# A change to a kernel

A Trainium2 kernel in raw Bass. Each change is traced through the code before it is run; then its result is given, and at the end why.

## The inputs

From the reference program:

~~~python
D_MODEL = 1024
BATCH = 1
SEQ = 256
DEPTH = 2
GRID_W = 64
N_BRANCH = 4
BRANCH_W = 256
HEAD_DIM = 64
ATT_HEADS = 4
ATT_KV_HEADS = 2
ATT_BLOCK = 128
ROPE_THETA = 10000.0
QK_EPS = 1e-6
RW_HEADS = 4
RW_DECAY_LORA = 64
RW_A_LORA = 64
RW_G_LORA = 128
RW_GN_EPS = 64e-5
RW_SIZES = (BRANCH_W, BRANCH_W, BRANCH_W, RW_DECAY_LORA, RW_DECAY_LORA, RW_A_LORA, RW_G_LORA)
RW_COLS = sum(RW_SIZES)
S5_GROUP = 16
S5_GROUPS = BRANCH_W // S5_GROUP
S5_STATE = 64
ML_HEADS = 4
ML_CHUNK = 64
ML_CONV_W = 5
IN_SIZES = (ATT_HEADS * HEAD_DIM, ATT_KV_HEADS * HEAD_DIM, ATT_KV_HEADS * HEAD_DIM, RW_COLS, BRANCH_W,
            2 * BRANCH_W, BRANCH_W, 2 * ML_HEADS, 2 * ML_HEADS, BRANCH_W)
IN_COLS = sum(IN_SIZES)
D_FF = 2816
N_EXPERTS = 8
TOP_K = 2
D_FF_EXPERT = 3584
N_DENSE = (DEPTH + 1) // 2
N_MOE = DEPTH // 2
ALPHA = (2 * DEPTH) ** 0.25
BETA = (8 * DEPTH) ** -0.25
LN_EPS = 1e-5
kernel_name = 'hybrid_gated_parallel_encoder'
~~~

The reference program's inputs, by name, type and shape:

~~~text
x: float32 [1, 256, 1024]
w_in: float32 [2, 1024, 2896]
b_in: float32 [2, 2896]
att_gq: float32 [2, 64]
att_gk: float32 [2, 64]
rw_mix: float32 [2, 2, 1088]
rw_w0: float32 [2, 2, 256]
rw_w2: float32 [2, 2, 64, 256]
rw_a0: float32 [2, 256]
rw_a2: float32 [2, 64, 256]
rw_g2: float32 [2, 128, 256]
rw_kk: float32 [2, 256]
rw_ka: float32 [2, 256]
rw_rk: float32 [2, 4, 64]
rw_ln_g: float32 [2, 256]
rw_ln_b: float32 [2, 256]
s5_lam_re: float32 [2, 2, 16, 64]
s5_lam_im: float32 [2, 2, 16, 64]
s5_log_dt: float32 [2, 2, 16]
s5_b_re: float32 [2, 16, 64, 16]
s5_b_im: float32 [2, 16, 64, 16]
s5_c_re: float32 [2, 2, 16, 16, 64]
s5_c_im: float32 [2, 2, 16, 16, 64]
s5_d: float32 [2, 256]
s5_glu_w: float32 [2, 256, 256]
s5_glu_b: float32 [2, 256]
ml_conv_w: float32 [2, 5, 512]
ml_conv_b: float32 [2, 512]
ml_ib: float32 [2, 2, 4]
ml_fb: float32 [2, 2, 4]
w_gate: float32 [2, 4, 1024, 1024]
b_gate: float32 [2, 4, 1024]
w_branch: float32 [2, 4, 256, 1024]
w_out: float32 [2, 1024, 1024]
ln1_g: float32 [2, 1024]
ln1_b: float32 [2, 1024]
ffn_w1: float32 [1, 1024, 2816]
ffn_w3: float32 [1, 1024, 2816]
ffn_w2: float32 [1, 2816, 1024]
moe_router: float32 [1, 1024, 8]
moe_w1: float32 [1, 8, 1024, 3584]
moe_w3: float32 [1, 8, 1024, 3584]
moe_w2: float32 [1, 8, 3584, 1024]
ln2_g: float32 [2, 1024]
ln2_b: float32 [2, 1024]
~~~

## The kernel

This version passes the check below. Parts that the changes do not touch are left out, as marked.

~~~python
from contextlib import ExitStack
import numpy as np
import concourse.bass as bass
from concourse import mybir
from concourse.alu_op_type import AluOpType as ALU
F32 = mybir.dt.float32
I32 = mybir.dt.int32
U32 = mybir.dt.uint32
ACT = mybir.ActivationFunctionType
AX = mybir.AxisListType.X
P = 128
T = 256
TT = T // P
D = 1024
# ... lines 15 to 18 left out
HD = 64
CH = 64
NCH = T // CH
# ... lines 22 to 26 left out
CAP = 88
# ... lines 28 to 45 left out
PV = {}
# ... lines 47 to 90 left out
        for lev in range(6):
# ... lines 92 to 114 left out
def encoder(nc, A):
    with ExitStack() as ctx:
        def sb(name, shape, dt=F32):
            return ctx.enter_context(nc.sbuf_tensor(name, shape, dt))
        def sem(name):
            return ctx.enter_context(nc.semaphore(name))
        banks = [ctx.enter_context(nc.psum_tensor(f"bank{i}", [P, 512], F32)) for i in range(8)]
        RB = 6
        ring = sb("ring", [P, RING, UNIT])
        x_tok = sb("x_tok", [P, TT, D])
# ... lines 125 to 150 left out
        def V(name, k=0, n=1):
            at, _ = PV[name]
# ... lines 153 to 156 left out
        ident = C("ident")
        EPS6, EPSG, EPSL, HALFPI = (C("eps", k, 1) for k in range(4))
        S = {n: sem(n) for n in (
            "bank_filled", "act_freed", "dve_freed", "act_step", "dve_step", "pool_step", "x_loaded", "ident_loaded", "cst_loaded", "pv_loaded", "pm_loaded", "pv2_loaded", "pm2_loaded",
            "lnp_loaded", "ln_cols_loaded", "xT_ready", "xT_ready_dve", "p_ready", "pads_zeroed", "unit_used", "stored",
            "at_qg", "at_sq", "at_rs", "at_qr", "at_v", "at_max", "at_exp", "at_p", "at_pT", "at_done",
            "rw_params", "rw_scaled", "rw_shift", "rw_th", "rw_tg", "rw_sg", "rw_ta", "rw_tw", "rw_gate", "rw_kk",
            "rw_sq", "rw_ss", "rw_bonus", "rw_V", "rw_cum", "rw_exp", "rw_feat", "rw_tok", "rw_M", "rw_CT", "rw_P",
# ... lines 165 to 178 left out
        issued = {}
        def inc(ins, name):
            issued[name] = issued.get(name, 0) + 1
            return ins.then_inc(S[name], 1)
        def stepper(eng, own):
            def step(ins, name=None, hold=True):
                name = name or own
                inc(ins, name)
                if hold:
                    eng.wait_ge(S[name], issued[name])
# ... lines 189 to 193 left out
        def add_unit(key, src, shape):
# ... lines 195 to 197 left out
            dst = slot(u)[:, 0:n].rearrange(f"p ({' '.join(names)}) -> p {' '.join(names)}",
                                            **dict(zip(names, shape)))
            units[key] = u
            stream.append((key, src, dst))
        first_ff = {}
        for L in range(DEPTH):
            for k, (j, n) in enumerate(IN_UNITS):
                add_unit(("in", L, k), A["w_in"][L, j:j + n].rearrange("n p c -> p n c"), (n, D))
            for br, k in MERGE_UNITS:
                if k < 4:
                    add_unit(("gate", L, br, k),
                             A["w_gate"][L, 8 * br + 2 * k:8 * br + 2 * k + 2].rearrange("n p c -> p n c"), (2, D))
                else:
                    add_unit(("branch", L, br), A["w_branch"][L, br], (2, D))
# ... lines 212 to 216 left out
                    add_unit(("ff", s), A["ffn"][s].unsqueeze(1), (1, UNIT))
        def slot_uses(u):
            return u // RING + 1
        def unit_wait(pe, key):
            u = units[key]
# ... lines 222 to 227 stand in the diff
        at_qg, at_sq, at_rs = area(0, 3, T), area(768, 3, T), area(1536, 3, T)
        at_t, at_qr = area(2304, 3, T), area(3072, 3, T)
        at_v = area(3840, TT, P)
        at_p, at_pT = area(4096, 4, TT, T), area(6144, 4, TT, T)
        rw_sh = area(0, 9, T)
        rw_a, rw_gate, rw_kk, rw_kp = (area(2304 + 512 * k, 2, T) for k in range(4))
        rw_cin, rw_cex = area(4352, 4, T), area(5376, 4, T)
        rw_AR = area(6400, 4, NCH, 2, CH)
        rw_BT, rw_KT = area(8448, 4, T), area(9472, 4, T)
        rw_tot, rw_etot = area(10496, 4, NCH), area(10512, 4, NCH)
        rw_Bt, rw_Kt, rw_Vt = area(10528, 4, NCH, HD), area(11552, 4, NCH, HD), area(12576, 2, NCH, HD)
        rw_MM = area(13088, 4, NCH, 4, CH)
        rw_X, rw_XT = area(17184, 16, CH), area(18208, 16, CH)
        rw_P = rw_cin.rearrange("p a b -> p (a b)").rearrange("p (m c) -> p m c", m=16)
        rw_CT = rw_cex.rearrange("p a b -> p (a b)").rearrange("p (m c) -> p m c", m=16)
        rw_S2 = area(4352, 2, 4, HD)
        rw_Z, rw_U, rw_T = area(4864, 4, HD), area(5120, 4, HD), area(5376, 4, HD)
        rw_Y = area(8448, 2, T)
# ... lines 246 to 267 left out
        merged = x_tok.rearrange("p a d -> p (a d)").rearrange("p (k t) -> p k t", k=KT)
        gate_old = proj[:, 0:14, :].rearrange("p a b -> p (a b)")[:, 0:7 * 512].rearrange("p (c n) -> p c n", c=7)
        def gate_chunk(br, k):
            if br == 2:
                return merged[:, 2 * k:2 * k + 2, :].rearrange("p a b -> p (a b)")
            if br == 1:
# ... lines 274 to 276 left out
            if br:
                return gate_old[:, k + 2, :]
            return gate_old[:, 6, :] if k == 2 else brT[:, 2, :, :].rearrange("p a b -> p (a b)")
        def gates_done(L, br, k):
            return 16 * L + GATES.index((br, k)) + 1
        def sums_done(L, br, k):
            return 16 * L + 4 * BRANCHES.index(br) + k + 1
        extra = [area(UNIT * k, UNIT) for k in range(EX_RING - RING)]
        ln_gb = area(9216, 2, D)
        ln_bs, ln_mv, ln_rstd = area(11264, TT, 2, 6), area(11288, TT, 2), area(11292, TT)
# ... lines 287 to 295 left out
        nine = [area(16676 + 20 * k, TT, NE + 2) for k in range(3)]
        rank9, choice9, weight9 = (a[:, :, 0:NE + 1] for a in nine)
        def resid(doubled):
            return C("resid", P * doubled, P)
        XT_READY = ("xT_ready", "xT_ready_dve")
# ... lines 301 to 308 stand in the diff
        BLOCKS = EX_STEPS // EX_RING
        HIDDEN_BANK, HIDDEN_LAST = (0, 1, 0, 1, 0, 1, 4), (3, 3, 2, 2, 2, 2, 7)
        ACTIVE_H = ff_h.rearrange("p a b -> p (a b)")[:, 0:EX_RING * CAP].rearrange("p (a b) -> p a b", a=EX_RING)
        ex_slot, ex_loaded = [], []
        for m in range(EX_RING):
            if m < len(extra):
                ex_slot.append(extra[m])
                ex_loaded.append((extra_loaded[m], 0))
            else:
                u = first_ff[1] + m - len(extra)
                ex_slot.append(slot(u))
                ex_loaded.append((slot_loaded[u % RING], slot_uses(u) - 1))
        @block.tensor
        def _(pe):
            def open_bank(name, release):
                n = len(jobs)
                if n >= RB:
                    pe.wait_ge(S[jobs[n - RB][0]], jobs[n - RB][1])
# ... lines 327 to 335 stand in the diff
            def transposed_x(call, ready):
                b = []
                for tt in range(TT):
                    ready(tt)
                    for g in range(4):
                        if tt == 0:
                            b.append(open_bank(("xT", call, g), XT_READY[g % 2]))
                        for k in range(2):
                            last = nc.tensor.transpose(b[g][:, k * T + tt * P:k * T + (tt + 1) * P],
                                                       x_tok[:, tt, (2 * g + k) * P:(2 * g + k + 1) * P], ident)
                        if tt == TT - 1:
                            fill(last)
            def residual(bank, tt, hf, doubled):
                for q in range(4):
                    last = mm(bank[:, q * P:(q + 1) * P], xT[:, 4 * hf + q, tt * P:(tt + 1) * P], resid(doubled),
                              start=(q == 0), stop=False, skip_group_check=True)
                return last
            def project(L):
                j = 0
                for k, (j0, n) in enumerate(IN_UNITS):
                    w = unit_wait(pe, ("in", L, k))
                    for i in range(n):
# ... lines 358 to 367 left out
                        if i == n - 1:
                            if not bank_full:
                                inc(last, "unit_used")
                            unit_ends(("in", L, k), "bank_filled" if bank_full else "unit_used")
                        if bank_full and j // 2 == S5_BU_AT:
                            s5_inputs(L)
                        if bank_full and j // 2 in S5_READ_AT:
                            s5_read(L, S5_READ_AT[j // 2])
# ... lines 376 to 393 left out
            def attention(L):
# ... lines 395 to 403 left out
                for n in range(4):
                    pe.wait_ge(S["at_p"], 4 * L + n + 1)
                    b = open_bank(("pT", L, n), "at_pT")
                    for st in range(2):
                        for tt in range(TT):
                            last = nc.tensor.transpose(b[:, st * T + tt * P:st * T + (tt + 1) * P],
                                                       at_p[:, n, tt, st * P:(st + 1) * P], ident)
# ... lines 411 to 422 left out
            def rwkv(L):
# ... lines 424 to 436 left out
                for q in range(2):
                    b = open_bank(("rwV", L, q), "rw_V")
                    for ch in range(NCH):
                        for h in (0, 64):
                            last = mm(b[h:h + 64, ch * 64:(ch + 1) * 64], rw_sh[h:h + 64, 4 + q, ch * CH:(ch + 1) * CH],
                                      ident[h:h + 64, h:h + 64], start=True, stop=True)
# ... lines 443 to 450 left out
                fill(last)
                gate(L, 0, 0)
                pe.wait_ge(S["rw_bonus"], L + 1)
                b = open_bank(("rwb", L), "dve_freed")
                fill(mm(b[:, :], C("sum64"), rw_bonus_in(), start=True, stop=True))
# ... lines 456 to 469 stand in the diff
                        for c in range(2):
                            ch = 2 * cp + c
                            for k, src in enumerate((rw_BT, rw_KT)):
                                for h in (0, 64):
                                    last = mm(b[h:h + 64, (2 * c + k) * P:(2 * c + k + 1) * P],
                                              src[h:h + 64, dp, ch * CH:(ch + 1) * CH],
                                              rw_AR[h:h + 64, dp, ch, :, :].rearrange("p a b -> p (a b)"),
# ... lines 477 to 482 stand in the diff
                        ml_rows(L)
                    for d in range(2):
                        n = 12 * L + 2 * lev + d
                        pe.wait_ge(S["rw_CT"], n + 1)
                        if lev:
                            pe.wait_ge(S["rw_X"], 10 * L + 2 * (lev - 1) + d + 1)
                        b = open_bank(("rwP", L, lev, d), "rw_P" if lev else "rw_X")
                        for m in range(8):
                            for h in (0, 64):
                                x = rw_X[h:h + 64, 8 * d + m, :] if lev else ident[h:h + 64, h:h + 64]
# ... lines 493 to 495 left out
                    for d in range(2):
                        if lev == 0:
                            continue
                        n = 12 * L + 2 * lev + d
                        pe.wait_ge(S["rw_P"], n - 2 * L - 1)
                        pe.wait_ge(S["rw_XT"], n - 1)
                        if lev < 5:
                            b = open_bank(("rwQ", L, lev, d), "rw_X")
                            for m in range(8):
                                for h in (0, 64):
                                    last = mm(b[h:h + 64, m * 64:(m + 1) * 64], rw_XT[h:h + 64, 8 * d + m, :],
                                              rw_P[h:h + 64, 8 * d + m, :], start=True, stop=True)
                            fill(last)
                        b = open_bank(("rwQT", L, lev, d), "rw_XT")
                        for m in range(8):
                            for h in (0, 64):
                                last = mm(b[h:h + 64, m * 64:(m + 1) * 64], rw_P[h:h + 64, 8 * d + m, :],
                                          rw_XT[h:h + 64, 8 * d + m, :], start=True, stop=True)
# ... lines 514 to 552 stand in the diff
                b = open_bank(("rwmu", L), "dve_freed")
                fill(mm(b[:, :], C("mean64"), rw_Y.rearrange("p a b -> p (a b)"), start=True, stop=True))
            def rwkv_variance(L):
                pe.wait_ge(S["rw_ysq"], L + 1)
                b = open_bank(("rwvar", L), "act_freed")
                fill(mm(b[:, :], C("mean64"), rw_q.rearrange("p a b -> p (a b)"), start=True, stop=True))
# ... lines 559 to 562 left out
            def s5_inputs(L):
                pe.wait_ge(S[("pm_loaded", "pm2_loaded")[L]], 16)
                pe.wait_ge(S["p_ready"], 12 * L + 1)
                for i in range(S5T):
                    h = 32 * (i % 4)
                    b = open_bank(("bu", L, i), "s5_bu")
                    for k, name in enumerate(("bre", "bim")):
# ... lines 570 to 572 left out
            def s5_read(L, n):
# ... lines 574 to 578 left out
                for k in range(4):
                    for i in range(4):
                        col = (0, 1, 2, 2)[k]
                        last = mm(banks[6 + half][32 * i:32 * i + 32, 0:T],
                                  s5_cc[:, col, (d * S5T + half * 4 + i) * 32:(d * S5T + half * 4 + i + 1) * 32],
                                  s5_pr[k][:, i, :], start=(d == 0 and k == 0), stop=(d == 1 and k == 3),
                                  skip_group_check=True)
# ... lines 586 to 608 left out
            def mlstm(L):
# ... lines 610 to 617 left out
                def scores(h):
# ... lines 619 to 625 left out
                    for d in range(2):
                        r = 4 * d + h
                        last = mm(two(b)[:, d, :], ident[0:8, r:r + 1].to_broadcast([8, P]), ml_row[4 + d][0:8, :],
# ... lines 629 to 654 left out
                for ct in range(2):
                    for tt in range(TT):
                        last = nc.tensor.transpose(b[:, ct * T + tt * P:ct * T + (tt + 1) * P],
                                                   ml_h[:, tt, ct * P:(ct + 1) * P], ident)
                fill(last)
            def gate(L, br, k):
                w = unit_wait(pe, ("gate", L, br, k))
                b = open_bank(("gate", L, br, k), "mg_gate")
# ... lines 663 to 667 left out
                unit_ends(("gate", L, br, k), "bank_filled")
            def branch(L, br, quarters):
                w = unit_wait(pe, ("branch", L, br))
                done, n = BRANCH_DONE[br]
                pe.wait_ge(S[done], n * (L + 1))
                for k in quarters:
                    b = open_bank(("br", L, br, k), "mg_sum")
                    for q in range(2):
# ... lines 676 to 682 stand in the diff
                for k in range(4):
                    residual(b[k], k // 2, k % 2, True)
                pe.wait_ge(S["mg_done"], 4 * (L + 1))
                for u in range(4):
                    w = unit_wait(pe, ("out", L, u))
                    order = [(c, k) for c in range(2) for k in range(4)]
                    if u == 3:
                        order = [(c, k) for k in range(4) for c in range(2)]
                    for c, k in order:
                        kt = 2 * u + c
                        last = mm(b[k][:, :], merged[:, kt, (k // 2) * P:(k // 2 + 1) * P],
                                  w[:, c, (k % 2) * 512:(k % 2 + 1) * 512], start=False, stop=(kt == KT - 1),
                                  skip_group_check=True)
# ... lines 696 to 699 left out
                    unit_ends(("out", L, u), "unit_used" if u < 3 else "bank_filled")
            def all_banks_free():
                for n in range(max(0, len(jobs) - RB), len(jobs)):
                    pe.wait_ge(S[jobs[n][0]], jobs[n][1])
# ... lines 704 to 711 left out
            def dense():
# ... lines 713 to 716 left out
                used_before["dense"] = issued["unit_used"]
                def hidden(s, i, first=True):
# ... lines 719 to 721 left out
                    h_products(ring[:, i, :], banks[i % 2], None if i or not first else 1)
                def down(s, i, last_step=False):
                    pe.wait_ge(S["h_ready"], s + 1)
                    for k in range(4):
                        last = mm(banks[2 + k][:, :], ff_h[:, i, (k // 2) * P:(k // 2 + 1) * P],
                                  ring[:, i, 2 * D + (k % 2) * 512:2 * D + (k % 2 + 1) * 512],
                                  start=False, stop=last_step, skip_group_check=True)
# ... lines 729 to 762 left out
            def experts():
                all_banks_free()
                for k in range(4):
                    residual(banks[4 + k], k // 2, k % 2, False).then_inc(S["z_filled"], 1)
# ... lines 767 to 785 left out
                def block(it, at):
# ... lines 787 to 793 left out
                    def down(s):
                        pe.wait_ge(S["h_ready"], steps + (h0 + s + 1))
                        for dt in range(KT):
                            for c in range(0, P, STRIP):
                                o = 2 * D + dt * P + c
                                last = mm(banks[2 + dt // 4][c:c + STRIP, dt % 4 * CAP:(dt % 4 + 1) * CAP],
                                          ex_slot[s][:, o:o + STRIP], ACTIVE_H[:, s, :],
                                          start=(s == 0 and dt % 4 == 0), stop=(s == EX_RING - 1),
                                          skip_group_check=True)
# ... lines 803 to 845 left out
                total = lambda k: mm(banks[FINAL_BANK[k]][:, :], ident, z_sum[:, k // 2, (k % 2) * 512:(k % 2 + 1) * 512],
                                     start=True, stop=False, skip_group_check=True)
# ... lines 848 to 850 left out
                turn_y(banks[0], 0, yT[:, 1, :, :], range(0, 4)).then_inc(S["yT_turned"], 1)
                turn_y(banks[1], 0, yT[:, 1, :, :], range(4, 8)).then_inc(S["yT_turned"], 1)
                total(3)
                pe.wait_ge(S["wT_ready"], passes * NE + 1)
                for hf in range(2):
                    pe.wait_ge(S[("ys_lo", "ys_hi")[hf]], 1)
                    for tt in range(TT):
                        last = mm(banks[FINAL_BANK[2 * tt + hf]][:, :], selwT[0:CAP, tt * P:(tt + 1) * P],
                                  ys[0:CAP, hf * 512:(hf + 1) * 512], start=False, stop=True, skip_group_check=True)
                last.then_inc(S["sc_filled"], 1)
            def gather(bank, at, cols):
                for tt in range(TT):
                    for c in range(0, P, STRIP):
                        last = mm(bank[c:c + STRIP, at:at + CAP], cols(tt, c), sel[:, tt, :], start=(tt == 0),
                                  stop=(tt == 1), skip_group_check=True)
                return last
            def strips(w, rhs, bank):
                for g in range(2):
                    for kt in range(KT):
                        for c in range(0, P, STRIP):
                            at = (g * KT + kt) * P + c
                            last = mm(bank[c:c + STRIP, g * CAP:(g + 1) * CAP], w[:, at:at + STRIP], rhs[:, kt, :],
                                      start=(kt == 0), stop=(kt == KT - 1), skip_group_check=True)
# ... lines 874 to 876 left out
            for L in range(DEPTH):
# ... lines 878 to 887 left out
                if L == 0:
                    dense()
                    assert len(jobs) % RB == 0
                    transposed_x(2, lambda tt: pe.wait_ge(S["ln_z2"], 2 * tt + 2))
                else:
# ... lines 893 to 901 stand in the diff
            return a.rearrange("p a b -> p (a b)")
        @block.scalar
        def _(act):
            step = stepper(act, "act_step")
            f = nc.scalar.activation
            def read_xT(call):
                for g in (0, 2):
                    b = bank_of(act, ("xT", call, g))
                    if call == 0:
                        ins = nc.scalar.copy(xT[:, 2 * g:2 * g + 2, :], two(b))
# ... lines 912 to 916 left out
                    step(ins, "xT_ready", hold=False)
            def gate(L, br, k):
                b = bank_of(act, ("gate", L, br, k))
                act.wait_ge(S["rw_params"], L + 1)
                if br == 3 and k < 2:
                    act.wait_ge(S["mg_sum"], sums_done(L, 0, k))
                for q in range(2):
                    ins = f(gate_chunk(br, k)[:, q * T:(q + 1) * T], two(b)[:, q, :], ACT.Tanh, scale=0.5,
                            bias=small[:, 64 + 8 * br + 2 * k + q:65 + 8 * br + 2 * k + q])
                step(ins, "mg_gate", hold=False)
            def project(L):
                act.wait_ge(S["pads_zeroed"], L + 1)
                for k in range((NTILE + 1) // 2):
                    b = bank_of(act, ("in", L, k))
                    for q in range(2):
                        j = 2 * k + q
                        if j < NTILE:
                            ins = f(proj[:, j, 2:2 + T], two(b)[:, q, :], ACT.Identity, bias=V("b_in", j))
                    step(ins, "p_ready", hold=False)
                    if k == S5_BU_AT:
                        for i in range(S5T):
                            b = bank_of(act, ("bu", L, i))
                            step(nc.scalar.copy(s5_bu[:, i, :, :], two(b)), "s5_bu", hold=False)
                    if k in S5_ANGLE_AT:
                        s5_angles(L, S5_ANGLE_AT[k])
# ... lines 942 to 971 left out
            def beside(L, lev):
                r = ml_row
                if lev == 1:
                    act.wait_ge(S["ml_conv"], L + 1)
                    step(f(flat(ml_th), flat(ml_y), ACT.Tanh, scale=0.5), "ml_tanh")
                    step(f(ml_so, proj[:, MO0:MO0 + 2, 2:2 + T], ACT.Tanh, scale=0.5), "ml_o", hold=False)
                if lev == 2:
# ... lines 979 to 982 left out
                if lev == 5:
                    act.wait_ge(S["ml_col"], L + 1)
                    step(f(ml_em[:, :, :], ml_col[:, :, 8:12], ACT.Exp, scale=-1.0), "ml_em")
            def rwkv(L):
# ... lines 987 to 1002 left out
                for q in range(2):
                    b = bank_of(act, ("rwV", L, q))
                    step(nc.scalar.copy(rw_Vt[:, q, :, :].rearrange("p a b -> p (a b)"), b[:, 0:T]), "rw_V")
                b = bank_of(act, ("rwss", L))
                step(f(rw_AR.rearrange("p a b c d -> p (a b c d)")[:, 0:512], b[:, :], ACT.Sqrt), "rw_ss")
                b = bank_of(act, ("rwg", L))
                step(nc.scalar.copy(flat(rw_gate), b[:, :]), "rw_gate")
                gate(L, 0, 0)
                gate(L, 0, 1)
                act.wait_ge(S["rw_cum"], L + 1)
                for dp in range(4):
                    v = lambda a: a[:, dp, :].rearrange("p (c t) -> p c t", c=NCH)
                    f(rw_AR[:, dp, :, 0, :], v(rw_cex), ACT.Exp)
                    f(rw_AR[:, dp, :, 1, :], v(rw_cin), ACT.Exp)
# ... lines 1017 to 1027 stand in the diff
                        if lev == 0:
                            continue
                        b = bank_of(act, ("rwP", L, lev, d))
                        step(nc.scalar.copy(flat(rw_P[:, 8 * d:8 * d + 8, :]), b[:, :]), "rw_P")
                    beside(L, lev)
                for s in range(NCH):
                    b = bank_of(act, ("rwZ", L, s))
                    step(nc.scalar.copy(flat(rw_Z), b[:, 0:T]), "rw_Z")
                    b = bank_of(act, ("rwU", L, s))
                    step(nc.scalar.copy(flat(rw_U), b[:, 0:T]), "rw_U")
            def s5_angles(L, n):
# ... lines 1039 to 1043 left out
                step(f(flat(s5_cos[n % 2]), flat(s5_rn), ACT.Sin, scale=-6.2831850, bias=HALFPI), "s5_cos", hold=False)
                step(f(flat(s5_sin[n % 2]), flat(s5_fr), ACT.Sin, scale=6.2831850), "s5_sin")
            def s5_end(L):
# ... lines 1047 to 1055 left out
                step(nc.scalar.copy(flat(at_v), b[:, 0:T]), "at_v")
# ... lines 1057 to 1063 left out
            def mlstm(L):
# ... lines 1065 to 1067 left out
                for tt in range(TT):
                    ins = nc.scalar.copy(ml_vt[:, tt, :, 0:HD],
                                         b[:, tt * W:(tt + 1) * W].rearrange("p (h c) -> p h c", h=4))
                step(ins, "ml_v", hold=False)
# ... lines 1072 to 1114 left out
            def experts():
# ... lines 1116 to 1148 left out
                nc.scalar.copy(ys[0:CAP, 0:512], banks[0][0:CAP, :]).then_inc(S["ys_lo"], 1)
# ... lines 1150 to 1179 left out
        def _(dve):
            step = stepper(dve, "dve_step")
            tt_, ts, stt, cp = (nc.vector.tensor_tensor, nc.vector.tensor_scalar, nc.vector.scalar_tensor_tensor,
# ... lines 1183 to 1271 left out
            def beside(L, lev):
                r = [x[0:8, :] for x in ml_row]
                taps = ((0, 1), (2, 3, 4), (), (), (), ())[lev]
                for k in taps:
                    for j in range(4):
                        src = proj[:, MQ0 + j, k:k + T]
# ... lines 1278 to 1302 left out
                if lev == 4:
                    b = bank_of(dve, ("mlT", L))
                    for k in range(4):
                        d = k % 2
                        dst = ml_col[:, :, 8 * (k // 2) + 2 * d:8 * (k // 2) + 2 * d + 2].rearrange("p h t -> p t h")
                        ins = cp(dst, b[:, k * 16:(k + 1) * 16].rearrange("p (t r) -> p t r", t=2)[:, :, 4 * d:4 * d + 4])
                    step(ins, "ml_col")
            def rwkv(L):
# ... lines 1311 to 1373 left out
                for dp in range(4):
                    for c2 in range(2):
                        b = bank_of(dve, ("rwM", L, dp, c2))
                        mask = C("cmask", 2 * CH * (dp // 2), 2 * CH)
                        step(tt_(rw_MM[:, dp, 2 * c2:2 * c2 + 2, :, :].rearrange("p c (k a) t -> p (c k) (a t)", k=2),
                                 b[:, :].rearrange("p (m c) -> p m c", m=4), bc(mask, 1, 4), ALU.mult), "rw_M",
                             hold=False)
                dve.wait_ge(S["rw_M"], issued["rw_M"])
                for lev in range(6):
                    for d in range(2):
                        dst = rw_CT[:, 8 * d:8 * d + 8, :]
                        src = rw_MM[:, 2 * d:2 * d + 2, :, 0, :].rearrange("p q c t -> p (q c) t")
# ... lines 1386 to 1402 left out
                for s in range(NCH):
                    ch = (s, NCH - 1 - s)
# ... lines 1405 to 1413 left out
                    for d in range(2):
                        y = rw_Y[:, :, ch[d] * CH:(ch[d] + 1) * CH]
                        src = b[:, d * P:(d + 1) * P].rearrange("p (q t) -> p q t", q=2)
# ... lines 1417 to 1450 left out
            def s5(L):
                q = lambda k: s5_q[:, k, :]
                for n in range(4):
                    cos, sin = s5_cos[n % 2], s5_sin[n % 2]
                    d, half = n // 2, n % 2
                    lane = d * S5T + half * 4
# ... lines 1457 to 1459 left out
                    br, bi = (s5_bu[:, 4 * half:4 * half + 4, k, :] for k in range(2))
# ... lines 1461 to 1500 left out
            def mlstm(L):
# ... lines 1502 to 1520 left out
                def read(h):
# ... lines 1522 to 1531 left out
                    for tt in range(TT):
                        ins = stt(ml_h[:, tt, h * HD:(h + 1) * HD], v[:, 2 + tt, 0:HD], dn[:, 2 + tt:3 + tt],
# ... lines 1534 to 1548 left out
            def read_xT(call):
                for g in (1, 3):
                    b = bank_of(dve, ("xT", call, g))
                    if call == 0:
                        ins = cp(xT[:, 2 * g:2 * g + 2, :], two(b))
# ... lines 1554 to 1558 left out
                    step(ins, "xT_ready_dve", hold=False)
            def products(L, br, quarters):
                for k in quarters:
                    b = bank_of(dve, ("br", L, br, k))
                    dve.wait_ge(S["mg_gate"], gates_done(L, br, k))
                    dst = flat(merged[:, 2 * k:2 * k + 2, :])
                    t = mg_t if br else mg_t0
                    step(stt(dst if br == 2 else t, gate_chunk(br, k), 1.0, b[:, :], ALU.add, ALU.mult), "mg_sum")
                    if br != 2:
                        step(tt_(dst, dst, t, ALU.add), "mg_done" if br == NBR - 1 else None)
            def dense_sums(tt, hf):
                if tt:
                    dve.wait_ge(S["unit_used"], used_before["dense"] + FF_STEPS)
                return banks[2 + 2 * tt + hf][:, :]
            def norm(k, sums, scale, name=None):
                for tt in range(TT):
# ... lines 1575 to 1594 stand in the diff
                    dve.wait_ge(S["unit_used"], s - 3 + before)
                tt_(ff_h[:, i, 0:n], ff_sl[:, i % 2, 0:n], bank[:, n:2 * n], ALU.mult).then_inc(S["h_ready"], 1)
            def dense():
                for s in range(4):
                    gate_hidden(s, s, T, banks[s % 2])
                for s in range(4, FF_STEPS):
                    gate_hidden(s, s % 4, T, banks[s % 2], used_before["dense"])
# ... lines 1602 to 1604 left out
                    if s in S5_TABLES_AT:
                        s5_tables(1, S5_TABLES_AT.index(s))
# ... lines 1607 to 1609 left out
            def router():
# ... lines 1611 to 1613 left out
                step(cp(logitsT[0:NE, :], b[0:NE, 0:T]), "ro_logits", hold=False)
                b = bank_of(dve, ("logits",))
                step(cp(R(1), b[:, 0:16]), "dve_freed")
# ... lines 1617 to 1620 left out
                step(cp(R(3), ro_idx[:, :, :].rearrange("p a b -> p (a b)")))
                m, ix = w2_(R(2)), w2_(R(3))
                step(tt_(R(4)[:, 0:2], m[:, :, 1], m[:, :, 0], ALU.subtract), "ro_diff")
# ... lines 1624 to 1635 left out
                step(cp(R(10), b[:, 0:16]))
                step(nc.vector.tensor_reduce(R(11)[:, 0:1], b[:, 16:24], AX, ALU.max), "dve_freed")
# ... lines 1638 to 1640 left out
                step(cp(n_pass[:, :], R(11)[:, 1:2]), "passes_ready", hold=False)
# ... lines 1642 to 1646 left out
            def experts():
# ... lines 1648 to 1662 left out
                def expert(it, e):
# ... lines 1664 to 1666 left out
                    for s in range(EX_STEPS):
# ... lines 1668 to 1670 left out
                        if s == 1:
                            dve.wait_ge(S["selw_turned"], it + 1)
                            cp(selwT[0:CAP, :], banks[6][0:CAP, 0:T]).then_inc(S["wT_ready"], 1)
                        if s == 2:
                            choose(e + 1)
                        if i == 3:
                            dve.wait_ge(S["y_turned"], at + b + 1)
                            cp(ys_part[0:CAP, :], banks[6][0:CAP, 2 * P:4 * P]).then_inc(S["ys_ready"], 1)
# ... lines 1679 to 1684 left out
                        for k in range(2):
                            normed(xg_next, 2 * b + k, banks[7][:, k * CAP:(k + 1) * CAP]).then_inc(S["xg_ready"], 1)
                        if b == BLOCKS - 1:
                            dve.wait_ge(S["xg_ready"], KT * it + 2 * KT)
                            cp(flat(xg), flat(xg_next)).then_inc(S["xg_moved"], 1)
# ... lines 1690 to 1692 left out
                        tt_(z, banks[5][:, :].rearrange("p (a d) -> p a d", a=TT), z, ALU.add).then_inc(S["z_added"], 1)
# ... lines 1694 to 1696 left out
                        for hf in range(2):
                            src, dst = banks[2 + hf][:, 0:4 * CAP], flat(y[:, 4 * hf:4 * hf + 4, :])
# ... lines 1699 to 1714 left out
                with dve.Fori(0, passes) as ps:
                    for e in range(NE):
                        expert(dve.snap(ps * NE + e), e)
                    ts(rank9, rank9, float(CAP), None, ALU.subtract).then_inc(S["rank_moved"], 1)
                    dve.wait_ge(S["rank_moved"], ps + 1)
                dve.wait_ge(S["selw_turned"], passes * NE + 1)
                cp(selwT[0:CAP, :], banks[6][0:CAP, 0:T]).then_inc(S["wT_ready"], 1)
                dve.wait_ge(S["yT_turned"], 2)
                cp(ys[0:CAP, 512:D], banks[1][0:CAP, :]).then_inc(S["ys_hi"], 1)
# ... lines 1724 to 1752 left out
        def _(sp):
            def load(u, end=None):
                _, src, dst = stream[u]
# ... lines 1756 to 1758 left out
                sp.dma_start(dst, src).then_inc(slot_loaded[u % RING], 16)
            for tt in range(TT):
                sp.dma_start(x_tok[:, tt, :], A["x"][tt * P:(tt + 1) * P, :]).then_inc(S["x_loaded"], 16)
# ... lines 1762 to 1780 left out
            def expert_unit(steps, s, src):
                sp.wait_ge(S["unit_used"], steps + (used_before["experts"] + s - EX_RING + 1))
                sp.dma_start(ex_slot[s % EX_RING], src).then_inc(ex_loaded[s % EX_RING][0], 16)
# ... lines 1784 to 1797 left out
            for n in range(2 * TT):
                tt, o = n // 2, slice((n % 2) * 512, (n % 2 + 1) * 512)
                sp.wait_ge(S["ln_done"], n + 1)
                sp.dma_start(A["out"][tt * P:(tt + 1) * P, o], x_tok[:, tt, o]).then_inc(S["stored"], 16)
            sp.wait_ge(S["stored"], 16 * 2 * TT)
        @block.gpsimd
        def _(pool):
# ... lines 1805 to 1808 left out
            def s5(L):
                def angles(n):
                    lane = n // 2 * S5T + n % 2 * 4
# ... lines 1812 to 1838 left out
            pool.dma_start(ln_gb[:, :, :], A["ln"].partition_broadcast(P)).then_inc(S["lnp_loaded"], 16)
# ... lines 1840 to 1889 left out
    for L in range(DEPTH):
# ... lines 1891 to 1906 left out
        for name, key in (("a0", "rw_a0"), ("kk", "rw_kk"), ("ka", "rw_ka"), ("rk", "rw_rk"), ("lng", "rw_ln_g"),
                          ("lnb", "rw_ln_b"), ("s5d", "s5_d"), ("glub", "s5_glu_b"), ("lre", "s5_lam_re"),
                          ("lim", "s5_lam_im"), ("convb", "ml_conv_b"), ("bgate", "b_gate")):
# ... lines 1910 to 1923 left out
        for name, key in (("bre", "s5_b_re"), ("bim", "s5_b_im")):
# ... lines 1925 to 1930 left out
        for name, key in (("cre", "s5_c_re"), ("cim", "s5_c_im")):
# ... lines 1932 to 1955 left out
~~~

## The check

Each version is built for the chip and then run in the instruction-level simulator with its race detector on. The run must end, and the outputs must be finite and agree with the reference within bounds. A version can fail by a data race, a semaphore race, a deadlock, NaN or inf, wrong values, a read of memory that it has not written, or a refusal by the build. The simulator fills memory that was never written with NaN and refuses most reads of bytes that still belong to an earlier tile.

## Change 1, to the kernel above

~~~diff
--- before.py
+++ after.py
@@ -222,6 +222,7 @@
             pe.wait_ge(slot_loaded[u % RING], 16 * slot_uses(u))
             return stream[u][2]
         jobs, job_at = [], {}
+        unfilled, filled_at = [], {}
         unit_end = {}
         used_before = {}
         block = ctx.enter_context(nc.Block())
@@ -301,8 +302,8 @@
         def wait_xT(eng, call, g):
             eng.wait_ge(S[XT_READY[g % 2]], 2 * call + g // 2 + 1)
         FILL_GATES = {1: (0, 3), 2: (1, 0), 3: (1, 1), 4: (1, 2), 5: (1, 3)}
-        ROWS_LEVEL = 3
-        S5_BU_AT, S5_READ_AT, S5_ANGLE_AT = 1, {5: 0, 8: 1, 11: 2}, {1: 0, 3: 1, 6: 2, 9: 3}
+        ROWS_LEVEL, TOKENS_LEVEL = 3, (1, 2)
+        S5_BU_AT, S5_READ_AT, S5_ANGLE_AT = 1, {6: 0, 8: 1, 11: 2}, {1: 0, 3: 1, 6: 2, 9: 3}
         S5_TABLES_AT, S5_WEIGHTS_AT = (4, 7, 12), 16
         BRANCH_DONE = [("at_done", 4), ("rw_done", 1), ("s5_done", 1), ("ml_done", 1)]
         FINAL_BANK = (4, 5, 7, 3)
@@ -327,9 +328,12 @@
                 count = 1 + sum(r == release for r, _ in jobs)
                 jobs.append((release, count))
                 job_at[name] = n
+                unfilled.append(name)
                 return banks[n % RB]
-            def fill(ins):
+            def fill(ins, name=None):
                 inc(ins, "bank_filled")
+                unfilled.remove(name or unfilled[0])
+                filled_at.update({k: issued["bank_filled"] for k in job_at if k not in unfilled and k not in filled_at})
             mm = nc.tensor.matmul
             def unit_ends(key, name):
                 unit_end[units[key]] = (name, issued[name])
@@ -456,14 +460,6 @@
                 gate(L, 0, 1)
                 gate(L, 0, 2)
                 pe.wait_ge(S["rw_feat"], L + 1)
-                for k, src in enumerate((rw_BT, rw_KT)):
-                    for dp in range(4):
-                        b = open_bank(("rwt", L, k, dp), "rw_tok")
-                        for ch in range(NCH):
-                            for h in (0, 64):
-                                last = mm(b[h:h + 64, ch * 64:(ch + 1) * 64], src[h:h + 64, dp, ch * CH:(ch + 1) * CH],
-                                          ident[h:h + 64, h:h + 64], start=True, stop=True)
-                        fill(last)
                 for dp in range(4):
                     for cp in range(2):
                         b = open_bank(("rwM", L, dp, cp), "rw_M")
@@ -477,6 +473,14 @@
                                               start=True, stop=True)
                         fill(last)
                 for lev in range(6):
+                    if lev in TOKENS_LEVEL:
+                        k = TOKENS_LEVEL.index(lev)
+                        for dp in range(4):
+                            b = open_bank(("rwt", L, k, dp), "rw_tok")
+                            for cp in range(2):
+                                last = nc.tensor.transpose(b[:, cp * P:(cp + 1) * P],
+                                                           (rw_BT, rw_KT)[k][:, dp, cp * P:(cp + 1) * P], ident)
+                            fill(last)
                     if lev in FILL_GATES:
                         gate(L, *FILL_GATES[lev])
                     if lev == ROWS_LEVEL + 1:
@@ -514,39 +518,40 @@
                         fill(last)
                 pe.wait_ge(S["rw_tok"], 8 * (L + 1))
                 pe.wait_ge(S["rw_XT"], 12 * (L + 1))
+                lanes = lambda s: [(dp, (s if dp < 2 else NCH - 1 - s), h) for dp in range(4) for h in (0, 64)]
+                def part(b, s, lhs, rhs, start=False, stop=False):
+                    for dp, ch, h in lanes(s):
+                        last = mm(b[h:h + 64, dp * 64:(dp + 1) * 64], lhs(dp, ch, h), rhs(dp, ch, h),
+                                  start=start and dp == 0, stop=stop, skip_group_check=True)
+                    return last
+                V = lambda dp, ch, h: rw_Vt[h:h + 64, dp % 2, ch, :]
+                AR = lambda k: lambda dp, ch, h: rw_AR[h:h + 64, dp, ch, k, :]
+                MM = lambda k: lambda dp, ch, h: rw_MM[h:h + 64, dp, ch, k, :]
+                XT = lambda dp, ch, h: rw_XT[h:h + 64, dp * 4 + ch, :]
+                lane = lambda a: lambda dp, ch, h: a[h:h + 64, dp, :]
+                chunk = lambda a: lambda dp, ch, h: a[h:h + 64, dp, ch, :]
+                z = open_bank(("rwZ", L, 0), "rw_Z")
+                part(z, 0, MM(2), V, start=True)
                 for s in range(NCH):
-                    lanes = [(dp, (s if dp < 2 else NCH - 1 - s), h) for dp in range(4) for h in (0, 64)]
-                    rw_S = rw_S2[:, s % 2, :, :]
+                    state = lane(rw_S2[:, s % 2, :, :])
                     pe.wait_ge(S["rw_S"], NCH * L + s + 1)
-                    b = open_bank(("rwZ", L, s), "rw_Z")
-                    for dp, ch, h in lanes:
-                        o = b[h:h + 64, dp * 64:(dp + 1) * 64]
-                        mm(o, rw_AR[h:h + 64, dp, ch, 0, :], rw_S[h:h + 64, dp, :], start=True, stop=False)
-                        last = mm(o, rw_MM[h:h + 64, dp, ch, 2, :], rw_Vt[h:h + 64, dp % 2, ch, :], start=False, stop=True)
-                    fill(last)
+                    fill(part(z, s, AR(0), state, stop=True), ("rwZ", L, s))
+                    y = open_bank(("rwY", L, s), "rw_Y")
+                    part(y, s, state, AR(1), start=True)
+                    part(y, s, V, MM(3))
+                    u = open_bank(("rwU", L, s), "rw_U")
                     pe.wait_ge(S["rw_Z"], NCH * L + s + 1)
-                    b = open_bank(("rwU", L, s), "rw_U")
-                    for dp, ch, h in lanes:
-                        last = mm(b[h:h + 64, dp * 64:(dp + 1) * 64], rw_XT[h:h + 64, dp * 4 + ch, :],
-                                  rw_Z[h:h + 64, dp, :], start=True, stop=True)
-                    fill(last)
+                    fill(part(u, s, XT, lane(rw_Z), start=True, stop=True), ("rwU", L, s))
+                    if s < NCH - 1:
+                        b = open_bank(("rwS", L, s), "dve_freed")
+                        part(b, s, chunk(rw_Kt), V, start=True)
                     pe.wait_ge(S["rw_U"], NCH * L + s + 1)
                     if s < NCH - 1:
-                        b = open_bank(("rwS", L, s), "dve_freed")
-                        for dp, ch, h in lanes:
-                            o = b[h:h + 64, dp * 64:(dp + 1) * 64]
-                            mm(o, rw_Bt[h:h + 64, dp, ch, :], rw_U[h:h + 64, dp, :], start=True, stop=False)
-                            last = mm(o, rw_Kt[h:h + 64, dp, ch, :], rw_Vt[h:h + 64, dp % 2, ch, :], start=False,
-                                      stop=True)
-                        fill(last)
-                    b = open_bank(("rwY", L, s), "rw_Y")
-                    for dp, ch, h in lanes:
-                        o = b[h:h + 64, dp * 64:(dp + 1) * 64]
-                        mm(o, rw_S[h:h + 64, dp, :], rw_AR[h:h + 64, dp, ch, 1, :], start=True, stop=False)
-                        mm(o, rw_U[h:h + 64, dp, :], rw_MM[h:h + 64, dp, ch, 1, :], start=False, stop=False)
-                        last = mm(o, rw_Vt[h:h + 64, dp % 2, ch, :], rw_MM[h:h + 64, dp, ch, 3, :], start=False,
-                                  stop=True)
-                    fill(last)
+                        fill(part(b, s, chunk(rw_Bt), lane(rw_U), stop=True), ("rwS", L, s))
+                    fill(part(y, s, lane(rw_U), MM(1), stop=True), ("rwY", L, s))
+                    if s < NCH - 1:
+                        z = open_bank(("rwZ", L, s + 1), "rw_Z")
+                        part(z, s + 1, MM(2), V, start=True)
                     branch(L, 0, (s,))
             def rwkv_mean(L):
                 pe.wait_ge(S["rw_Y"], NCH * (L + 1))
@@ -676,7 +681,7 @@
                         for ct in range(2):
                             last = mm(two(b)[:, q, :], w[:, ct, (2 * k + q) * P:(2 * k + q + 1) * P],
                                       brT[:, br, ct, :], start=(ct == 0), stop=(ct == 1))
-                    fill(last)
+                    fill(last, ("br", L, br, k))
                 unit_ends(("branch", L, br), "bank_filled")
             def out_projection(L):
                 b = [open_bank(("out", L, k), "ln_z") for k in range(4)]
@@ -893,9 +898,8 @@
                     router()
                     experts()
         def bank_of(eng, key):
-            n = job_at[key]
-            eng.wait_ge(S["bank_filled"], n + 1)
-            return banks[n % RB]
+            eng.wait_ge(S["bank_filled"], filled_at[key])
+            return banks[job_at[key] % RB]
         def two(b):
             return b[:, :].rearrange("p (a b) -> p a b", a=2)
         def flat(a):
@@ -1017,11 +1021,16 @@
                 f(flat(rw_etot), flat(rw_tot), ACT.Exp)
                 step(f(flat(rw_BT), flat(rw_cin), ACT.Exp, scale=-1.0), "rw_exp")
                 gate(L, 0, 2)
-                for k, dst in enumerate((rw_Bt, rw_Kt)):
-                    for dp in range(4):
-                        b = bank_of(act, ("rwt", L, k, dp))
-                        step(nc.scalar.copy(dst[:, dp, :, :].rearrange("p a b -> p (a b)"), b[:, 0:T]), "rw_tok")
                 for lev in range(6):
+                    if lev in TOKENS_LEVEL:
+                        k = TOKENS_LEVEL.index(lev)
+                        for dp in range(4):
+                            b = bank_of(act, ("rwt", L, k, dp))
+                            for odd in (0, 64):
+                                for h in (0, 64):
+                                    ins = nc.scalar.copy((rw_Bt, rw_Kt)[k][h:h + 64, dp, odd // 64::2, :],
+                                                         b[odd:odd + 64, 0:T].rearrange("p (c t) -> p c t", c=2)[:, :, h:h + 64])
+                            step(ins, "rw_tok", hold=False)
                     for d in range(2):
                         if d == 0 and lev in FILL_GATES:
                             gate(L, *FILL_GATES[lev])
@@ -1575,20 +1584,22 @@
                     for hf in range(2):
                         step(nc.vector.bn_stats(ln_bs[:, tt, hf, :], sums(tt, hf)), hold=hf == 1)
                     step(nc.vector.bn_aggr(ln_mv[:, tt, :], flat(ln_bs[:, tt, :, :])), "ln_sum")
+                    if k == 3:
+                        dve.wait_ge(S["lnp_loaded"], 16)
+                        for hf in range(2):
+                            o = slice(hf * 512, (hf + 1) * 512)
+                            step(stt(x_tok[:, tt, o], sums(tt, hf), ln_mv[:, tt, 0:1], ln_gb[:, 0, o], ALU.subtract,
+                                     ALU.mult), hold=hf == 1)
                     dve.wait_ge(S["ln_sd"], TT * k + tt + 1)
                     step(nc.vector.reciprocal(ln_rstd[:, tt:tt + 1], ln_rstd[:, tt:tt + 1]))
                     for hf in range(2):
-                        step(ts(x_tok[:, tt, hf * 512:(hf + 1) * 512], sums(tt, hf), ln_mv[:, tt, 0:1],
-                                ln_rstd[:, tt:tt + 1], ALU.subtract, ALU.mult), name, hold=False)
-                if k == 3:
-                    dve.wait_ge(S["lnp_loaded"], 16)
-                    dve.wait_ge(S["dve_step"], issued["dve_step"])
-                    for tt in range(TT):
-                        for hf in range(2):
-                            o = slice(hf * 512, (hf + 1) * 512)
-                            step(tt_(x_tok[:, tt, o], x_tok[:, tt, o], ln_gb[:, 0, o], ALU.mult))
-                            step(tt_(x_tok[:, tt, o], x_tok[:, tt, o], ln_gb[:, 1, o], ALU.add), "ln_done",
-                                 hold=False)
+                        o = slice(hf * 512, (hf + 1) * 512)
+                        if k == 3:
+                            step(stt(x_tok[:, tt, o], x_tok[:, tt, o], ln_rstd[:, tt:tt + 1], ln_gb[:, 1, o], ALU.mult,
+                                     ALU.add), "ln_done", hold=False)
+                        else:
+                            step(ts(x_tok[:, tt, o], sums(tt, hf), ln_mv[:, tt, 0:1], ln_rstd[:, tt:tt + 1], ALU.subtract,
+                                    ALU.mult), name, hold=False)
             def gate_hidden(s, i, n, bank, before=None):
                 dve.wait_ge(S["h_silu"], s + 1)
                 if before is not None:
~~~

### Trace

1. The hunks in order.
 - `unfilled, filled_at` are new build-time tables.
 - `TOKENS_LEVEL = (1, 2)` is new, and `S5_READ_AT` moves read 0 from projection pair 5 to pair 6.
 - `open_bank` and `fill` track open jobs by name.
 - In PE `rwkv`, the eight `rwt` banks leave the place before `rwM`, become full transposes and sit in levels 1 and 2.
 - The four-step recurrence is split into `part` calls; Z, Y and S banks now stay open across waits.
 - `branch` names its fill.
 - `bank_of` waits for `filled_at[key]`.
 - The ACT `rw_tok` copies move into levels 1 and 2, four copies per bank, no hold.
 - DVE `norm` for k == 3 uses two fused passes over `x_tok`.

2. Bookkeeping. Does an unnamed `fill` ever take the wrong entry? It removes `unfilled[0]`. `transposed_x` and `out_projection` open four banks and fill them in opening order, so position equals the old `n + 1`. Out-of-order fills occur only in the recurrence, and each is named: `("rwZ", L, s)`, `("rwU", L, s)`, `("rwS", L, s)`, `("rwY", L, s)`, `("br", L, br, k)`. At each fill only the removed key is new in `filled_at`, with value `issued["bank_filled"]`. PE completes matmuls in program order, so that count means the bank is complete. The tensor block is traced first, as `job_at` already required.

3. Recurrence ring. Index jobs from Z0 = 0: Y0 1, U0 2, S0 3, Z1 4, br0 5, Y1 6, U1 7, S1 8, Z2 9, br1 10, Y2 11, U2 12, S2 13, Z3 14, br2 15, Y3 16, U3 17, br3 18. Each open waits for the job six earlier.
 - Y1 waits Z0 (rw_Z), U1 waits Y0 (rw_Y), S1 waits U0, Z2 waits S0 (dve_freed), br1 waits Z1.
 - Y2 waits br0 (mg_sum), U2 waits Y1, S2 waits U1, Z3 waits S1.
 - Last trip: Y3 waits br1, U3 waits Y2, br3 waits U2.
 Is any awaited job still unfilled at that point on PE? Z1 is filled at the start of s=1, before br1 opens; Y0 is filled in s=0. None is unfilled, so no self-wait. Opening order per release name (rw_Z, rw_U, rw_Y, dve_freed, mg_sum) still equals fill order, which keeps `count` right.

4. Could the engines wait in a circle? At s, PE fills Z, then parts of Y, waits rw_Z, fills U, starts S, waits rw_U, fills S, fills Y, opens Z(s+1), then br(s). ACT consumes Z then U. DVE's S and Y fills arrive in the former order S, Y. Opening Z(s+1) needs the DVE release of S(s-1) only, and PE had already waited `rw_S` at s. The DVE lines placing `products` are left out, but br0 is first required at Y2, later than the old requirement at Z2. No cycle follows.

5. PSUM bits. `start=start and dp == 0` gives start to two matmuls, h = 0 and h = 64. The Trainium skill's PSUM page says that start clears the bank's bits over the quadrants written: 0-1, then 2-3. So dp 1 to 3 find clear bits and overwrite, and the first group's bits are not touched by the second. Later parts carry start False and add. U uses the same form once. Between parts PE works in other banks: for s=0, Z, Y, U, S are four different ring entries; with Z1 and br0 there are six. The bank is not read before its fill, so no collision with this job's own reader arises. Row tile h always writes column half h, so two row tiles do not meet in one quadrant.

6. Operands against the removed lines. Z: AR 0 with state, MM 2 with V. U: XT with Z. S: Kt with V, Bt with U. Y: state with AR 1, V with MM 3, U with MM 1. All nine argument orders match the removed calls. At s, `lanes(s)` uses chunk s for dp < 2 and 3-s otherwise; the early Z for s+1 passes `s + 1`. `AR(k)` and `MM(k)` bind k by closure argument.

7. Overwrites. Does ACT replace `rw_U` while Y(s) needs it? ACT writes U(s+1) after the fill of U(s+1), behind Y(s)'s last part on PE. `rw_Z` likewise follows Z(s+1), behind U(s). State buffer s%2 is rewritten for s+2 only after S(s+1) is filled; Y(s) has read it. The early MM 2 × V for Z0 stands before the `rw_S` wait: MM is covered by `rw_CT` (DVE waits `rw_M` first), and `rw_Vt` by the `rw_tok` wait, since ACT held `rw_V` earlier. Closed.

8. Local `V` in PE `rwkv` shadows the outer `V(name, ...)`. An earlier use in that function would fail the build. Printed PE lines use `C(...)`; lines 424-436 are left out. A per-partition vector has little use as a matmul operand there.

9. Token transposes. Input `[:, dp, cp*128:(cp+1)*128]` is [128 channels, 128 tokens], giving b[token, cp*128 + channel]. Chunk 2cp+1 sits in partitions 64-127. For odd = 64, h = 0: dst `[0:64, dp, 1::2, :]` is [64, 2, 64] for chunks 1, 3; source `b[64:128]` viewed [64, 2, 128], columns 0:64, is [64, 2, 64]. That is src[h+c, dp, ch*64+t], as before. Columns 0:256 are all written by cp 0 and 1. FP32 transpose into an FP32 bank is used elsewhere; ACT reads PSUM and writes SBUF with start partitions 0 or 64.

10. Order around them. Four ACT copies, increment on the last: ACT's queue is strict FIFO, and `project` signals pairs in the same manner. PE level 1: rwt ×4, gate (0,3), rwP. ACT level 1: rwt ×4, gate, rwP. Same order, also at level 2. Level 0 has only two rwP jobs, released by DVE. PE's `rw_tok` wait for 8(L+1) precedes the Kt/Bt reads. No hold is needed on ACT, as ACT's later printed work does not read Bt/Kt and writes them again only behind PE's `rw_tok` wait.

11. Longer life of `rw_BT` (8448-9471) and `rw_KT` (9472-10495), now read until level 2. `rw_Y` at 8448 is written only after Y0 is filled, behind the transposes. `rw_P`, `rw_CT`, `rw_X`, `rw_XT` and `rw_MM` lie elsewhere. The addresses of `ml_y`, `ml_th` and `gate_chunk(1, k)` are left out. A DVE write there at level 1 over KT could race; the printed lines do not show one.

12. `S5_READ_AT` 6: PE fills pair 6, then reads s5 product 0. ACT's angles(2) after pair 6 needs that filled bank, and angles(0), (1) come at 1 and 3. Read 1 stays at 8. No circle is visible.

13. `norm`, k == 3. `bn_aggr` is held under `ln_sum`, then (sum - mean)·gamma goes to `x_tok`; the hf 1 hold covers both halves. Then `ln_sd`, held reciprocal, and value·rstd + beta, with `ln_done` in order tt, hf, as SP stores. The algebra equals LN. ACT touches variance and `ln_rstd`, not the mean's bytes by a write. `lnp_loaded` is awaited before gamma is read. `name` is no longer incremented for k == 3; the printed tail waits on `ln_done` alone. Both SBUF inputs start at partition 0.

14. Weighing. No certain fault was met. The riskiest new access is the late PE read of `rw_KT` at level 2; against `rw_Y` it closes by `bank_of`'s wait on `filled_at[key]`, while hidden areas leave a residual chance of a race. The split accumulation closes by `start=start and dp == 0`. The forecast is a pass.

Verdict before the run: it passes the check (chance of passing: 83 in 100).

### Result

The version failed with a data race.

~~~text
PsumBankConflict: PSUM bank conflict (core 0): PE WRITE(bank1) and the earlier DVE READ(bank1) both use PSUM bank 1, partitions 0-31, and nothing orders them: the earlier instruction is DVE instruction #276 and engine PE is only synchronized with DVE instructions through #275.
Prior Instruction I-7791 : DVE TensorTensor wait:S[bank_filled]>=80 out=[dt.float32@arena_set+18208:[[19328, 128], [1, 512]]] in=[dt.float32@bank1_set:[[512, 128], [1, 512]], dt.float32@arena_set+18208:[[19328, 128], [1, 512]]] op=AluOpType.add  update:S[rw_XT]++1
Current Instruction I-896 :  PE Matmult wait:S[rw_XT]>=1 out=[dt.float32@bank1_set:[[512, 128], [1, 128]]] in=[dt.float32@cst_set:[[4008, 128], [1, 128]], dt.float32@arena_set+10240:[[19328, 128], [1, 128]]] start_tensor_calc=True stop_tensor_calc=True is_transpose=True tile_size=(128, 128) tile_position=(0, 0) 
~~~

## Trying a fix

PE transposes `rw_KT` at 9472 + 3·256 = 10240, the job `("rwt", 0, 1, 3)`, into bank 1 after `rw_XT` >= 1. Six jobs earlier stands `("rwQT", 0, 1, 0)`, which DVE #276 still reads. `open_bank` derives that 1 by counting `rwQT` jobs, ten per layer. But `rw_XT` rises twelve times per layer: PE's own waits `n - 1` and `12 * (L + 1)` show two steps at level 0 without a bank. The true count is 3. Formerly `rwQ` at level 2 reused this bank, behind PE's explicit wait for 3; moving `rwt` into `TOKENS_LEVEL` exposed the error. The level-2 `rwP` now reuses `("rwQT", 0, 1, 1)` with count 2 instead of 4. A repair must add 2 per layer begun. Doing so in `open_bank` mends every reuse, in both layers, and keeps the move.

~~~diff
--- before.py
+++ after.py
@@ -327,4 +327,6 @@
                     pe.wait_ge(S[jobs[n - RB][0]], jobs[n - RB][1])
                 count = 1 + sum(r == release for r, _ in jobs)
+                if release == "rw_XT":
+                    count += 2 * (name[1] + 1)
                 jobs.append((release, count))
                 job_at[name] = n
~~~

The transpose now waits for `rw_XT` >= 3, the update of DVE #276, and the level-2 `rwP` for 4. In layer 1 the first `rwQT` gets 10 + 1 + 4 = 15, matching its increment. DVE needs only banks filled earlier for those steps, so a circle is unlikely. The last count is 24, equal to PE's final wait. Left-out areas over `rw_KT` and the unseen place of `products` remain risks of a second fault. Chance of passing: 77 in 100.

The patched version passed the check.

The run confirms that the corrected `rw_XT` thresholds remove the conflict, in both layers, without a deadlock; the patched version was not run on a chip. The patch cures the fault, adds no order beyond the true release, and gives up none of the change. "A repair must add 2 per layer begun" overstates: a wait for 3 before the level-2 `rwt` opens would also order this pair. That DVE "needs only banks filled earlier" rested partly on left-out lines.

## Why change 1 failed

The rule is that a bank may be reused only after its previous job's release, so some wait ahead of the reuse has to cover the semaphore value that this release really reaches: the threshold in `open_bank`, or another wait of PE before it. The Trainium skill's PSUM page says that PE and VectorE in one bank and quadrant at once raise `PSUM_COLLISION` and give wrong reads. An early transpose would also overwrite the product, so a chip can be harmed (not run). Before the change, PE's explicit `rw_XT` wait stood ahead of the reuse and hid the low count.

The trace in hindsight. Step 3 counted the ring only for the recurrence, and said that opening order per release name "keeps `count` right" for names there. No step applied this to rwQT's release, `"rw_XT"`. Steps 10 and 11 placed the rwt banks in levels 1 and 2 and checked copy order and operand lifetimes, but never which job each open displaces, nor whether its threshold matches the real increment.

Printed lines showed the mismatch: the final PE wait on `rw_XT` against the `if lev == 0: continue` before the rwQT opens. In layer 1 the first computed count was 11, already met by layer 0's twelve increments.

For level 2's rwP d 0, `pe.wait_ge(S["rw_CT"], n + 1)`, a wait for 5, stands before the open and likely hid the low count there, since DVE's level loop makes that increment after level 1 (part of that loop is left out). In the patched version the threshold is right in any case.

Step 6 also says nine argument orders; there are eight: Z two, U one, S two, Y three.

To carry over. When jobs are inserted into a ring whose release counts come from counting jobs, recompute for each displaced job the semaphore value its release really reaches, increments made without a bank included. Check too whether a later explicit wait had been hiding a low count and now comes after the reuse.
